# A change to a kernel

A Trainium2 kernel in raw Bass. Each change is traced through the code before it is run; then its result is given, and at the end why.

## The inputs

From the reference program:

~~~python
D_MODEL = 2048
BATCH = 1
SEQ = 256
DEPTH = 1
GRID_W = 64
CTX_LEN = 256
EPS = 1e-6
F32 = jnp.float32
SSD_D_INNER = 2048
SSD_HEADDIM = 64
SSD_HEADS = SSD_D_INNER // SSD_HEADDIM
SSD_GROUPS = 4
SSD_STATE = 128
SSD_CHUNK = 128
SSD_CONV = 5
SSD_GN = SSD_GROUPS * SSD_STATE
SSD_XBC = SSD_D_INNER + 2 * SSD_GN
HY_WIDTH = 2048
HY_ORDER = 2
HY_SHORT = 3
HY_EMB = 33
HY_BANDS = (HY_EMB - 1) // 2
HY_FILTER_HIDDEN = 64
HY_DECAY_TARGET = 1e-2
HY_FAST_DECAY_PCT = 0.3
HY_SLOW_DECAY_PCT = 1.5
N_BRANCH = 2
COL_Z = 0
COL_XBC = COL_Z + SSD_D_INNER
COL_DT = COL_XBC + SSD_XBC
COL_HY = COL_DT + 2 * SSD_HEADS
COL_GATE = COL_HY + (HY_ORDER + 1) * HY_WIDTH
IN_COLS = COL_GATE + N_BRANCH * D_MODEL
MOE_GROUPS = 4
MOE_PER_GROUP = 4
MOE_EXPERTS = MOE_GROUPS * MOE_PER_GROUP
MOE_HIDDEN = 512
MOE_TOPK = 2
kernel_name = 'hybrid_ssd_hyena_hmoe_dit_block'
~~~

The reference program's inputs, by name, type and shape:

~~~text
x: float32 [1, 256, 2048]
c: float32 [1, 2048]
ctx: float32 [1, 256, 2048]
c_ctx: float32 [2048]
ada_w: float32 [1, 2048, 12288]
ada_b: float32 [1, 12288]
norm1_g: float32 [1, 2048]
w_in: float32 [1, 2048, 15424]
ssd_conv_w: float32 [1, 5, 3072]
ssd_conv_b: float32 [1, 3072]
ssd_dt_bias: float32 [1, 2, 32]
ssd_a_log: float32 [1, 2, 32]
ssd_d: float32 [1, 32]
ssd_norm_g: float32 [1, 2048]
w_ssd_out: float32 [1, 2048, 2048]
hy_conv_w: float32 [1, 3, 6144]
hy_conv_b: float32 [1, 6144]
hy_f_w1: float32 [1, 33, 64]
hy_f_b1: float32 [1, 64]
hy_f_freq1: float32 [1, 64]
hy_f_w2: float32 [1, 64, 64]
hy_f_b2: float32 [1, 64]
hy_f_freq2: float32 [1, 64]
hy_f_w3: float32 [1, 64, 8192]
hy_bias: float32 [1, 2, 2048]
w_hy_out: float32 [1, 2048, 2048]
gate_b: float32 [1, 4096]
w_o: float32 [1, 2048, 2048]
norm2_g: float32 [1, 2048]
moe_w_rg: float32 [1, 2048, 4]
moe_b_rg: float32 [1, 4]
moe_w_re: float32 [1, 2048, 16]
moe_b_re: float32 [1, 16]
moe_w_gate: float32 [1, 16, 2048, 512]
moe_w_up: float32 [1, 16, 2048, 512]
moe_w_down: float32 [1, 16, 512, 2048]
final_g: float32 [2048]
~~~

## The kernel

This version passes the check below. Parts that the changes do not touch are left out, as marked.

~~~python
import math
from contextlib import ExitStack
import numpy as np
import concourse.bass as bass
from concourse import mybir
F32 = mybir.dt.float32
F32R = mybir.dt.float32r
ACT = mybir.ActivationFunctionType
ALU = mybir.AluOpType
AX_X = mybir.AxisListType.X
ds = bass.ds
P = 128
# ... lines 13 to 19 left out
HEADS, HDIM, GROUPS, STATE, CONV = 32, 64, 4, 128, 5
GH = HEADS // GROUPS
GC = GH * HDIM
# ... lines 23 to 48 left out
def shape_constants():
# ... lines 50 to 60 left out
    dec = np.stack([decay[o] for o in order], axis=1)
    dec[0, 3] = 0.0
# ... lines 63 to 69 left out
    fwd = np.stack([np.cos(even_re * at), np.cos(odd * at), np.sin(even_im * at), np.sin(odd * at)], axis=1)
# ... lines 71 to 78 left out
    return {"tri": as32(tri.transpose(1, 0, 2)), "feats": as32(feats.T), "decay": as32(dec),
            "fwd": as32(fwd), "spec": as32(spec), "idft": as32(inv),
            "slots": as32(np.tile(np.arange(P), (P, 1)))}
class Steps:
    def __init__(self, sem):
        self.sem, self.base, self.i, self.per, self.local = sem, 0, None, 0, 0
    def inc(self, ins):
        ins.then_inc(self.sem, 1)
        self.local += 1
        return self.at()
# ... lines 89 to 91 left out
    def own(self, eng, ins):
        eng.wait_ge(self.sem, self.inc(ins))
    def enter(self, i, per, start=0):
        self.base, self.local, self.i, self.per = self.base + self.local - start * per, 0, i, per
    def leave(self, end):
        assert self.local == self.per, (self.local, self.per)
        self.base, self.local, self.i = self.base + end * self.per, 0, None
# ... lines 99 to 147 left out
def build(nc, io, consts):
    ctx = ExitStack()
    with ctx:
        k = Box()
        addr = [(nc.sbuf_base + 63) // 64 * 64]
        end = nc.sbuf_usable_end
        def place(name, shape, dt=F32, at=None):
# ... lines 155 to 157 left out
            assert where + size <= end, (name, where + size - end)
# ... lines 159 to 170 left out
        k.own = Steps(sem("dve_own"))
        k.psum = [ctx.enter_context(nc.psum_tensor(f"bank{b}", [P, 512], F32)) for b in range(8)]
# ... lines 173 to 177 left out
        for part, name in enumerate(("h_hi", "h_lo")):
            start = k.where["h"][0] + part * 4 * 2 * KT * L
# ... lines 180 to 196 left out
        def ada_strips(pe, bank, j, w):
            kt = j // 2
            for n in range(2):
                strip = 2 * (j % 2) + n
                mm = pe.matmul(bank[32 * strip:32 * strip + 32, :], k.cpad[:, kt, :], w[:, 0, n * 512:(n + 1) * 512],
# ... lines 202 to 230 left out
        with nc.Block() as block:
# ... lines 232 to 265 left out
            def _(pe):
# ... lines 267 to 269 left out
                def ada(i, slabs):
                    for j in slabs:
                        st.wait_full(pe, i, 32, j)
                        ada_strips(pe, k.psum[i], j, st.slot(j, 1)).then_inc(s.raw_used, 1)
# ... lines 274 to 289 left out
                ada(0, range(16))
# ... lines 291 to 300 left out
                ada(0, range(16, 32))
# ... lines 302 to 306 left out
                for kt in range(KT):
                    ada(1, range(2 * kt, 2 * kt + 2))
# ... lines 309 to 313 left out
            def _(act):
# ... lines 315 to 320 left out
                for t in range(4):
                    if t:
                        act.wait_ge(own.sem, own.at())
                    own.inc(act.activation(junk[:], toks[:, t, :], ACT.Square,
# ... lines 325 to 342 left out
            def _(dve):
# ... lines 344 to 350 left out
                def sine_argument(bank, b, freq):
                    own.own(dve, dve.tensor_scalar(farg[:, 0, :], bank[:, 0:L], fvec[:, b:b + 1],
# ... lines 353 to 432 left out
        with nc.Block() as block:
# ... lines 434 to 598 left out
            def _(dve):
# ... lines 600 to 602 left out
                def conv(i, p, both):
# ... lines 604 to 609 left out
                    for c in range(2):
                        own.inc(dve.tensor_scalar(acc[:, c, 0:n], pad[:, c, 0:n], w(VEC_AT["ssd_conv_w"], c),
                                                  w(VEC_AT["ssd_conv_b"], c), ALU.mult, ALU.add))
                    for tap in range(1, CONV):
                        for c in range(2):
# ... lines 615 to 619 left out
                            own.inc(ins)
# ... lines 621 to 669 left out
                    dve.wait_ge(s.exps, 1)
                    own.own(dve, dve.tensor_tensor(ex[:, 2:6, :], ex[:, 2:6, :], dtr[:], ALU.mult))
                def body(i, first=False, last=False):
                    for j in range(4):
                        st.split_lo(dve, i, 8, j)
                        if first and j == 1:
                            step_lows()
                    if not first:
                        tokens(i - 1, 0)
                        conv(i - 1, 1, True)
                    else:
                        step_copy()
                    for j in range(4, 8):
                        st.split_lo(dve, i, 8, j)
                        if first and j == 5:
                            softplus()
                    if not first:
                        tokens(i - 1, 1)
                    conv(i, 0, not last)
                    if first:
                        decay_rest()
                body(0, first=True)
                with dve.Fori(1, 5) as i:
                    own.enter(i, 20, 1)
                    body(i)
                    own.leave(5)
                body(5, last=True)
                conv(5, 1, False)
        st.done += 48
        st.base += 48
        ch, cl = k.where["h_hi"][0] + 4 * KT * L, k.where["h_lo"][0] + 4 * KT * L
        k.y = place("y", [P, TT, D], at=ch)
        h0 = place("p3_h0", [P, 2, GC], at=cl)
        hin = place("p3_hin", [P, 2, GC], at=after("p3_h0"))
        cbm = place("p3_cbm", [P, TT, 2, P], at=after("p3_hin"))
        bg = place("p3_bg", [P, 4, P], at=after("p3_cbm"))
        spans0 = place("p3_spans0", [P, 2, 4, P], at=after("p3_bg"))
        hi0, lo0 = k.where["w_hi"][0], k.where["w_lo"][0]
        xsg = place("p3_xsg", [P, TT, GC], at=hi0)
        bgt = place("p3_bgt", [P, L], at=after("p3_xsg"))
        cgt = place("p3_cgt", [P, L], at=after("p3_bgt"))
        tmp = place("p3_tmp", [P, GC], at=after("p3_cgt"))
        dec = place("p3_dec", [P, 2, 4, P], at=after("p3_tmp"))
        mix = place("p3_mix", [P, 2, 2, 4, P], at=lo0)
        spans1 = place("p3_spans1", [P, 2, 4, P], at=after("p3_mix"))
        spans = [spans0, spans1]
        assert after("p3_dec") <= hi0 + 4 * 4 * SUB and after("p3_spans0") <= cl + 4 * KT * L
        xw = place("p3_xw", [P, 6, GC], at=after("wdt"))
        arow = place("p3_arow", [P, 512], at=hi0 + 3 * 4 * SUB)
        brow = place("p3_brow", [P, 512], at=after("p3_arow"))
        assert after("p3_brow") <= after("w_hi")
        s = Box()
        (s.ada_used, s.ada_row, s.ada_dma, s.ada_sum, s.ada_free, s.staged, s.cb, s.xw, s.states, s.hin, s.yoff, s.spans, s.spans_b,
         s.between, s.dec, s.mix, s.ydiag, s.ydone) = sems(
            "p3", "ada_used", "ada_row", "ada_dma", "ada_sum", "ada_free", "staged", "cb", "xw", "states", "hin", "yoff", "spans",
            "spans_b", "between", "dec", "mix", "ydiag", "ydone")
        ada_b = io["ada_b"][0:1, 2 * D:]
        ada_rows = nc.dram_tensor("ada_rows", (1, 4 * D), F32, kind="Internal").ap()
        k.ada_rows = ada_rows[0]
        with nc.Block() as block:
            @block.sync
            def _(sp):
                st.feed(sp, GROUPS, 32, lambda i, j: ada_src(i + 2, j), s.ada_used, lambda j: z_src(0, j))
            @block.gpsimd
            def _(pool):
                pool.memset(brow[:], 0.0).then_inc(s.ada_sum, 1)
                pool.wait_ge(s.ada_sum, 1)
                pool.sem_inc(s.ada_free, 1)
                with pool.Fori(0, GROUPS) as g:
                    pool.dma_start(brow[0:P:32, :], ada_b[:, ds(g * D, D)].rearrange("a (n c) -> (a n) c", n=4)
                                   ).then_inc(s.ada_dma, 16)
                    pool.wait_ge(s.ada_dma, g * 32 + 16)
                    pool.wait_ge(s.ada_row, g + 2)
                    pool.tensor_tensor(arow[:], arow[:], brow[:], ALU.add).then_inc(s.ada_sum, 1)
                    pool.wait_ge(s.ada_sum, g + 2)
                    pool.sem_inc(k.pool_turn, 1)
                    pool.dma_start(ada_rows[:, ds(g * D, D)].rearrange("a (n c) -> (a n) c", n=4), arow[0:P:32, :]
                                   ).then_inc(s.ada_dma, 16)
                    pool.wait_ge(s.ada_dma, g * 32 + 32)
                    pool.sem_inc(s.ada_free, 1)
# ... lines 750 to 768 stand in the diff
                            pe.matmul(k.psum[1 + d][:], bg[:, TT + t, :], xw[:, 2 * d + t, :],
# ... lines 770 to 789 stand in the diff
                    def within(z):
                        pe.wait_ge(s.mix, g * 4 + z + 1)
                        c, q = z // 2, z % 2
# ... lines 793 to 812 stand in the diff
                act.sem_inc(s.ada_row, 1)
                with act.Fori(0, GROUPS) as g:
                    act.wait_ge(s.ydone, g + 1)
                    act.activation(bgt[:], k.xbc_act[:, ds(g, 1), 0:L].rearrange("p a n -> p (a n)"), ACT.Copy)
                    act.activation(cgt[:], k.ct[:, ds(g, 1), :].rearrange("p a n -> p (a n)"),
                                   ACT.Copy).then_inc(s.staged, 1)
                    def spans_b(z):
                        if z >= 2:
                            act.wait_ge(s.between, g * 4 + z - 1)
                        for h in range(4):
                            col = 4 * (z % 2) + h + HEADS
                            ins = act.activation(spans[z % 2][:, 1, h, :], k.above, ACT.Copy,
                                                 scale=adr[:, z // 2, ds(g * GH + col, 1)])
                        ins.then_inc(s.spans_b, 1)
                    def decays(z):
# ... lines 828 to 834 stand in the diff
                    decays(0)
                    spans_b(2)
                    decays(1)
                    spans_b(3)
                    decays(2)
                    decays(3)
                    act.wait_ge(s.ada_used, g * 32 + 32)
                    act.wait_ge(s.ada_free, g + 1)
                    act.activation(arow[:], k.psum[0][:], ACT.Copy).then_inc(s.ada_row, 1)
            @block.vector
            def _(dve):
                own = k.own
                dve.sem_inc(s.ydone, 1)
                def heads(table, n, col, g):
                    return table[:, n, ds(g * GH + col, GH)].unsqueeze(2).to_broadcast([P, GH, HDIM])
                def by_head(a):
                    return a.rearrange("p (h n) -> p h n", h=GH)
                with dve.Fori(0, GROUPS) as g:
                    own.enter(g, 27)
                    dve.tensor_copy(bg[:], k.xb[:, :, ds(g * STATE + D, STATE)])
                    dve.tensor_copy(xsg[:], k.xb[:, 0:TT, ds(g * GC, GC)]).then_inc(s.staged, 1)
                    for d in range(2):
                        for t in range(TT):
                            own.inc(dve.tensor_tensor(by_head(xw[:, 2 * d + t, :]),
                                                      by_head(k.xb[:, TT + t, ds(g * GC, GC)]),
                                                      heads(ex, 4 + t, HEADS * d, g), ALU.mult))
                    for d in range(2):
                        ins = dve.tensor_tensor(by_head(xw[:, 4 + d, :]), by_head(k.xb[:, d, ds(g * GC, GC)]),
                                                heads(ex, 2 + d, HEADS * d, g), ALU.mult)
                        if d == 0:
                            own.inc(ins)
                    ins.then_inc(s.xw, 1)
                    def spans_f(z):
                        if z >= 2:
                            dve.wait_ge(s.between, g * 4 + z - 1)
                        for h in range(4):
                            ins = dve.tensor_scalar(spans[z % 2][:, 0, h, :], k.below,
                                                    adr[:, z // 2, ds(g * GH + 4 * (z % 2) + h, 1)], None, ALU.mult)
                        ins.then_inc(s.spans, 1)
                    spans_f(0)
                    spans_f(1)
                    dve.wait_ge(s.cb, g + 1)
                    for c in range(TT):
                        for d, table in ((0, k.upper), (1, k.lower)):
                            own.inc(dve.tensor_tensor(cbm[:, c, d, :], k.psum[5][:, c * P:(c + 1) * P],
                                                      table, ALU.mult))
                    dve.wait_ge(s.states, g + 1)
                    for d in range(2):
                        own.inc(dve.tensor_copy(h0[:, d, :], k.psum[1 + d][:]))
                    for d in range(2):
                        dve.wait_ge(own.sem, own.at(1))
                        own.inc(dve.tensor_tensor(by_head(hin[:, d, :]), by_head(h0[:, d, :]),
                                                  heads(ex, 6 + d, HEADS * d, g), ALU.mult))
                    for d in range(2):
                        dve.wait_ge(own.sem, own.at(1))
                        own.inc(dve.tensor_tensor(hin[:, d, :], hin[:, d, :], k.psum[3 + d][:], ALU.add))
                    dve.wait_ge(own.sem, own.at())
                    dve.sem_inc(s.hin, 1)
                    def mixing(z):
                        dve.wait_ge(s.dec, g * 4 + z + 1)
                        if z >= 2:
                            dve.wait_ge(s.ydiag, g * 4 + z - 1)
                        for h in range(4):
                            for d in range(2):
                                ins = dve.scalar_tensor_tensor(
                                    out=mix[:, z % 2, d, h, :], in0=dec[:, z % 2, h, :],
                                    scalar=dtr[:, z // 2, ds(g * GH + HEADS * d + 4 * (z % 2) + h, 1)],
                                    in1=cbm[:, z // 2, d, :], op0=ALU.mult, op1=ALU.mult)
                        ins.then_inc(s.mix, 1)
                    mixing(0)
                    spans_f(2)
# ... lines 906 to 912 stand in the diff
                                                       heads(ex, c, HEADS, g), ALU.mult))
                        own.own(dve, dve.tensor_tensor(y, y, tmp[:], ALU.add))
                        own.own(dve, dve.tensor_tensor(by_head(tmp[:]), by_head(xsg[:, c, :]), heads(bc, 4, 0, g),
                                                       ALU.mult))
                        own.own(dve, dve.tensor_tensor(y, y, tmp[:], ALU.add))
                    mixing(2)
                    mixing(3)
# ... lines 920 to 926 stand in the diff
        st.done += 128
        k.ys_hi = place("ys_hi", [P, KT, L], F32R, at=free)
        k.ys_lo = place("ys_lo", [P, KT, L], F32R, at=after("ys_hi"))
        low = after("ys_lo")
        gz = place("p4_gz", [P, TT, GC], at=low)
        sq = place("p4_sq", [P, GC], at=after("p4_gz"))
        full4 = place("p4_full", [P, 4, L], at=after("p4_sq"))
        nrm = place("p4_nrm", [P, 8], at=after("p4_full"))
        k.merged = place("merged", [P, KT, L], at=cl)
        z = Box()
        (z.gate, z.yz, z.sq, z.ms, z.root, z.scaled, z.turned, z.full, z.hi, z.lo, z.sig, z.kept, z.kept0) = sems(
            "p4", "gate", "yz", "sq", "ms", "root", "scaled", "turned", "full", "hi", "lo", "sig", "kept", "kept0")
        def gate_out_src(half, w_out):
            def src(i, j):
                if j < 4:
                    return w_in[:, 4 * j:4 * j + 4, ds(i * 256 + COL_GATE + half * D, 256)]
                return w_out[:, 4 * (j - 4):4 * (j - 4) + 4, ds(i * 256, 256)]
            return src
        w_ssd = wview(io["w_ssd_out"][0])
        def gate_src(g, q):
            return w_in[:, 4 * q:4 * q + 4, ds(g * 256 + COL_GATE, 256)]
        def ssd_out_src(b, q):
            return w_ssd[:, 4 * q:4 * q + 4, b * 256:(b + 1) * 256]
        def hy_src(j):
            i, part, b = j // 24, j % 24 // 8, j % 8
            return w_in[:, 4 * (b % 4):4 * (b % 4) + 4, ds(i * 512 + COL_HY + part * D + (b // 4) * 256, 256)]
        GATE0, OUT0, HY0, GATE1 = 32, 36, 68, 164
        def out_step(n):
            return ((0, 0), (0, 1), (0, 2), (1, 0), (1, 1), (1, 2), (0, 3), (1, 3))[n] if n < 8 else (n // 4, n % 4)
        def branch_src(i, n):
            if n < GATE0:
                return z_src(n // 8, n % 8)
            if n < OUT0:
                return gate_src(0, n - GATE0)
            if n < HY0:
                return ssd_out_src(*out_step(n - OUT0))
            if n < GATE1:
                return hy_src(n - HY0)
            return gate_src(1 + (n - GATE1) // 4, n % 4)
        hyo_src = gate_out_src(1, wview(io["w_hy_out"][0]))
        fwd = place("p6_fwd", [P, 4, P], at=ch)
        spec = place("p6_spec", [P, 4, P], at=after("p6_fwd"))
        idft = place("p6_idft", [P, 4, L], at=after("p6_spec"))
        decay = place("p6_decay", [P, 4, 512], at=after("p6_idft"))
        assert after("p6_decay") <= ch + 4 * KT * L
        brow = place("p6_brow", [1, 512], at=k.where["tri"][0] + 4 * P)
        w3 = place("p6_w3", [P, 512], at=k.where["cpad"][0])
        pad = place("p6_pad", [P, 2, XPAD], at=low)
        v = place("p6_v", [P, 4, L], at=after("p6_pad"))
        x1 = place("p6_x1", [P, 4, L], at=after("p6_v"))
        x2 = place("p6_x2", [P, 4, L], at=after("p6_x1"))
        fold = place("p6_fold", [P, 4, 2, P], at=after("p6_x2"))
        tok = place("p6_tok", [P, 2, 512], at=after("p6_fold"))
        hs = place("p6_hs", [P, 4, 512], at=after("p6_tok"))
        ktab = place("p6_ktab", [P, 4, 512], at=after("p6_hs"))
        s = Box()
        (s.zeroed, s.tables, s.w3, s.decay, s.padded, s.summed, s.conved, s.folded, s.turned,
         s.tcopied, s.hgen, s.hmul, s.nabs, s.nadd, s.nsum, s.bfly, s.kmm, s.kcopy, s.umm, s.prod, s.vmm,
         s.z2, s.full, s.hi, s.merged, s.pool) = sems(
            "p6", "zeroed", "tables", "w3", "decay", "padded", "summed", "conved", "folded",
            "turned", "tcopied", "hgen", "hmul", "nabs", "nadd", "nsum", "bfly", "kmm", "kcopy", "umm", "prod",
            "vmm", "z2", "full", "hi", "merged", "pool")
        w3_d = io["hy_f_w3"][0].rearrange("f (o b n) -> f o b n", o=2, b=2)
        LEAD = (CONV - HY_SHORT) // 2
        NB = 31
        def lanes(i):
            return 6 if i < 4 else 7
        with nc.Block() as block:
            @block.sync
            def _(sp):
                st.feed(sp, 1, 192, branch_src, st.lo_ready, lambda j: hyo_src(0, j))
            @block.gpsimd
            def _(pool):
                pool.wait_ge(z.lo, GROUPS)
                pool.memset(pad[:], 0.0).then_inc(s.zeroed, 1)
                def load_filter(n):
                    if n:
                        pool.wait_ge(s.bfly, n)
                    o = n % 2
                    cols = slice((n // 2) * 512, (n // 2) * 512 + 512)
# ... lines 1007 to 1031 left out
                pool.dma_start(fwd[:], consts["fwd"]).then_inc(s.tables, 16)
# ... lines 1033 to 1047 left out
            def _(pe):
# ... lines 1049 to 1104 left out
                def project(b):
# ... lines 1106 to 1109 left out
                    for q in range(4):
                        j = HY0 + 4 * b + q
                        pe.wait_ge(st.lo_ready, j + 1 + st.base)
                        for c in range(2):
                            bank = k.psum[2 * (b % 2) + c]
                            for kk in range(4 if b < 24 else 0):
                                kt = 4 * q + kk
                                cols = slice(c * P, (c + 1) * P)
                                mm = pe.matmul(bank[:], st.hi(j, 4)[:, kk, cols], h_both[:, :, 0, kt, :],
                                               start=(kt == 0), stop=False)
                                mm = pe.matmul(bank[:, 0:L], st.lo(j, 4)[:, kk, cols], k.h_hi[:, 0, kt, :],
# ... lines 1121 to 1154 left out
                def turn(n):
# ... lines 1156 to 1158 left out
                    for part in range(2):
                        for c in range(4):
                            tr = pe.transpose(k.psum[4 + part][:, c * P:(c + 1) * P], fold[:, c, part, :], k.ident)
                    tr.then_inc(s.turned, 1)
                def forward(n):
                    pe.wait_ge(s.tcopied, n + 1)
                    pe.wait_ge(s.kcopy, 4 * n + 4)
                    for m in range(4):
                        mm = pe.matmul(k.psum[4 + m][:], fwd[:, m, :], tok[:, m // 2, :], start=True, stop=True)
# ... lines 1168 to 1199 left out
            def _(act):
# ... lines 1201 to 1276 left out
                def keep_turned(n):
# ... lines 1278 to 1280 left out
                    for part in range(2):
                        ins = act.activation(tok[:, part, :], k.psum[4 + part][:], ACT.Copy)
# ... lines 1283 to 1312 left out
            def _(dve):
# ... lines 1314 to 1361 left out
                def conv(b):
                    i, part, half = b // 6, b % 6 // 2, b % 2
# ... lines 1364 to 1369 left out
                    if i and part == 0:
                        dve.wait_ge(s.folded, 2 * i - 1)
                    if i and part == 1:
                        dve.wait_ge(s.folded, 2 * i)
                    if i and part == 2:
                        dve.wait_ge(s.hi, i)
                    tile = i * 4 + part * KT + 2 * half
                    dst = (v, x1, x2)[part]
# ... lines 1378 to 1383 left out
                    for c in range(2):
                        own.inc(dve.tensor_scalar(out[c], tap(c, 0), w("hy_conv_w", c), w("hy_conv_b", c),
                                                  ALU.mult, ALU.add))
                    for t in (1, 2):
                        for c in range(2):
# ... lines 1389 to 1391 left out
                            if t == 1:
                                own.inc(ins)
# ... lines 1394 to 1410 left out
                def taps(n):
                    dve.wait_ge(s.nsum, n + 1)
                    own.inc(dve.tensor_tensor(brow[:], brow[:], k.psum[6][0:1, :], ALU.mult))
                    at = 40 + 4 * (n % 2)
                    own.inc(dve.reciprocal(k.small[:, at:at + 4], k.psum[7][:, 0:4]))
                    dve.wait_ge(own.sem, own.at())
                    own.own(dve, dve.tensor_tensor(hs[0:1, 0, :], hs[0:1, 0, :], brow[:], ALU.add))
                    own.inc(dve.tensor_tensor(ktab[:, 0:2, :], hs[:, 0::2, :], hs[:, 1::2, :], ALU.add))
# ... lines 1419 to 1421 left out
                def product(n):
# ... lines 1423 to 1428 left out
                    own.inc(dve.tensor_tensor(yim[0], im[0], kim[0], ALU.mult))
                    own.inc(dve.tensor_tensor(yre[0], re[0], kre[0], ALU.mult))
                    own.inc(dve.tensor_tensor(yre[1], re[1], kre[1], ALU.mult))
                    own.inc(dve.tensor_tensor(tb, im[1], kim[1], ALU.mult))
                    own.inc(dve.tensor_tensor(ta[0:R], re[0][0:R], kim[0][0:R], ALU.mult))
                    own.inc(dve.tensor_tensor(yim[1], re[1], kim[1], ALU.mult))
                    dve.wait_ge(own.sem, own.at(4))
                    own.inc(dve.tensor_tensor(yre[0][0:R], yre[0][0:R], yim[0][0:R], ALU.subtract))
                    dve.wait_ge(own.sem, own.at(3))
                    own.inc(dve.tensor_tensor(yre[1], yre[1], tb, ALU.subtract))
                    dve.wait_ge(own.sem, own.at(1))
                    own.inc(dve.tensor_tensor(yim[0][0:R], im[0][0:R], kre[0][0:R], ALU.mult))
                    dve.wait_ge(own.sem, own.at(1))
                    own.inc(dve.tensor_tensor(tb, im[1], kre[1], ALU.mult))
                    dve.wait_ge(own.sem, own.at(1))
                    own.inc(dve.tensor_tensor(yim[0][0:R], yim[0][0:R], ta[0:R], ALU.add))
                    dve.wait_ge(own.sem, own.at(1))
                    own.inc(dve.tensor_tensor(yim[1], yim[1], tb, ALU.add))
# ... lines 1447 to 1491 left out
        hh = k.where["h_hi"][0]
        mt_lo_at, gt1_at = hh, hh + 4 * KT * L
        gt1 = place("gt1", [P, D], at=hh)
# ... lines 1495 to 1532 left out
        first = nc.alloc_sbuf_tensor_at("first", [P, MG], mybir.dt.int32, offset=after("halves8"))
# ... lines 1534 to 1537 left out
        squares = place("squares", [P, TT, D], at=hh)
# ... lines 1539 to 1604 left out
        with nc.Block() as block:
# ... lines 1606 to 1646 left out
            def _(pe):
# ... lines 1648 to 1751 left out
                def project(e, slab, q, bank):
                    n = slab(e, q)
                    pe.wait_ge(st.lo_ready, n + 1 + st.base)
                    for kk in range(2):
                        kt = 2 * q + kk
                        w = (st.hi(n, 2)[:, kk, :], st.lo(n, 2)[:, kk, :])
                        if little(e):
                            mm = mm2(k.psum[bank][:], lt[:, kt, :], w, kt == 0, kt == KT - 1)
                            continue
                        for t in range(tiles_of(e)):
                            mm = mm3(pe, k.psum[bank + t][:], acts(e, kt, t), w, kt == 0, kt == KT - 1)
                    mm.then_inc(st.w_used, 1)
                def fold(bank, a):
                    for ft in range(4):
                        mm = pe.matmul(k.psum[bank][:, ft * SM:(ft + 1) * SM], sg[:, a, ft * P:(ft + 1) * P], halves8[:],
# ... lines 1767 to 2004 left out
            def _(dve):
# ... lines 2006 to 2228 left out
                def add_up(e, n):
# ... lines 2230 to 2238 left out
                    else:
                        for t in range(TT):
                            bank = k.psum[4 + 2 * (n % 2) + t]
                            if e:
                                ins = dve.tensor_tensor(k.macc[:, t, cols], bank[:], k.macc[:, t, cols], ALU.add)
                            else:
                                ins = dve.tensor_copy(k.macc[:, t, cols], bank[:])
# ... lines 2246 to 2361 left out
~~~

## The check

Each version is built for the chip and then run in the instruction-level simulator with its race detector on. The run must end, and the outputs must be finite and agree with the reference within bounds. A version can fail by a data race, a semaphore race, a deadlock, NaN or inf, wrong values, a read of memory that it has not written, or a refusal by the build. The simulator fills memory that was never written with NaN and refuses most reads of bytes that still belong to an earlier tile.

## Change 1, to the kernel above

~~~diff
--- before.py
+++ after.py
@@ -750,19 +750,19 @@
             @block.tensor
             def _(pe):
                 with pe.Fori(0, GROUPS) as g:
-                    def ada(part):
-                        if part == 0:
+                    def ada(first, end):
+                        if first == 0:
                             pe.wait_ge(s.ada_row, g + 1)
-                        for j in range(4 * part, 4 * part + 4):
+                        for j in range(2 * first, 2 * end):
                             st.wait_full(pe, g, 32, j)
                             ada_strips(pe, k.psum[0], j, st.slot(j, 1)).then_inc(s.ada_used, 1)
+                    ada(0, 2)
                     pe.wait_ge(s.staged, g * 2 + 2)
                     for c in range(TT):
                         mm = pe.matmul(k.psum[5][:, c * P:(c + 1) * P], bgt[:, c * P:(c + 1) * P],
                                        cgt[:, c * P:(c + 1) * P], start=True, stop=True)
                     mm.then_inc(s.cb, 1)
-                    ada(0)
-                    ada(1)
+                    ada(2, 4)
                     pe.wait_ge(s.xw, g + 1)
                     for d in range(2):
                         for t in range(TT):
@@ -770,20 +770,13 @@
                                       start=(t == 0), stop=(t == TT - 1))
                     pe.matmul(k.psum[3][:], bg[:, 0, :], xw[:, 4, :], start=True, stop=True)
                     pe.matmul(k.psum[4][:], bg[:, 1, :], xw[:, 5, :], start=True, stop=True).then_inc(s.states, 1)
-                    ada(2)
-                    ada(3)
-                    pe.wait_ge(s.hin, g + 1)
-                    for bank, c, state in ((5, 0, h0[:, 0, :]), (6, 0, hin[:, 1, :]), (7, 1, hin[:, 0, :]),
-                                           (1, 1, h0[:, 1, :])):
-                        mm = pe.matmul(k.psum[bank][:], cgt[:, c * P:(c + 1) * P], state, start=True, stop=True)
-                    mm.then_inc(s.yoff, 1)
                     def between(z):
                         pe.wait_ge(s.spans, g * 4 + z + 1)
                         pe.wait_ge(s.spans_b, g * 4 + z + 1)
                         if z >= 2:
                             pe.wait_ge(s.dec, g * 4 + z - 1)
                         for h in range(4):
-                            o = k.psum[2 + z % 2][:, h * P:(h + 1) * P]
+                            o = k.psum[6 + z % 2][:, h * P:(h + 1) * P]
                             pe.matmul(o, spans[z % 2][:, 0, h, :], k.upper, start=True, stop=False)
                             mm = pe.matmul(o, spans[z % 2][:, 1, h, :], k.lower, start=False, stop=True)
                         mm.then_inc(s.between, 1)
@@ -793,20 +786,30 @@
                         for h in range(4):
                             hh = (q * 4 + h) * HDIM
                             for d in range(2):
-                                mm = pe.matmul(k.psum[4 + c][:, hh:hh + HDIM], mix[:, z % 2, d, h, :],
+                                mm = pe.matmul(k.psum[5 - 4 * c][:, hh:hh + HDIM], mix[:, z % 2, d, h, :],
                                                xsg[:, c, hh:hh + HDIM], start=(d == 0), stop=(d == 1))
                         mm.then_inc(s.ydiag, 1)
+                    def carried():
+                        pe.wait_ge(s.hin, g + 1)
+                        for bank, c, state in ((1, 0, h0[:, 0, :]), (2, 0, hin[:, 1, :]), (3, 1, hin[:, 0, :]),
+                                               (4, 1, h0[:, 1, :])):
+                            mm = pe.matmul(k.psum[bank][:], cgt[:, c * P:(c + 1) * P], state, start=True, stop=True)
+                        mm.then_inc(s.yoff, 1)
                     between(0)
+                    ada(4, 5)
                     between(1)
-                    ada(4)
+                    ada(5, 6)
+                    carried()
+                    ada(6, 8)
                     within(0)
                     between(2)
-                    ada(5)
+                    ada(8, 10)
                     within(1)
+                    ada(10, 11)
                     between(3)
-                    ada(6)
+                    ada(11, 13)
                     within(2)
-                    ada(7)
+                    ada(13, 16)
                     within(3)
             @block.scalar
             def _(act):
@@ -828,7 +831,7 @@
                         act.wait_ge(s.between, g * 4 + z + 1)
                         if z >= 2:
                             act.wait_ge(s.mix, g * 4 + z - 1)
-                        act.activation(dec[:, z % 2, :, :].rearrange("p h n -> p (h n)"), k.psum[2 + z % 2][:],
+                        act.activation(dec[:, z % 2, :, :].rearrange("p h n -> p (h n)"), k.psum[6 + z % 2][:],
                                        ACT.Exp).then_inc(s.dec, 1)
                     spans_b(0)
                     spans_b(1)
@@ -906,7 +909,7 @@
                     mixing(1)
                     spans_f(3)
                     dve.wait_ge(s.yoff, g + 1)
-                    for c, fwd, bwd in ((0, 5, 6), (1, 7, 1)):
+                    for c, fwd, bwd in ((0, 1, 2), (1, 3, 4)):
                         y = k.y[:, c, ds(g * GC, GC)]
                         own.inc(dve.tensor_tensor(by_head(y), by_head(k.psum[fwd][:]), heads(ex, c, 0, g), ALU.mult))
                         own.own(dve, dve.tensor_tensor(by_head(tmp[:]), by_head(k.psum[bwd][:]),
@@ -920,7 +923,7 @@
                     for c in range(TT):
                         y = k.y[:, c, ds(g * GC, GC)]
                         dve.wait_ge(s.ydiag, g * 4 + 2 * c + 2)
-                        own.inc(dve.tensor_tensor(y, y, k.psum[4 + c][:], ALU.add))
+                        own.inc(dve.tensor_tensor(y, y, k.psum[5 - 4 * c][:], ALU.add))
                     dve.wait_ge(own.sem, own.at())
                     dve.sem_inc(s.ydone, 1)
                     own.leave(GROUPS)
~~~

### Trace

Step 1, the diff in order.
- PE `ada(part)` becomes `ada(first, end)`, slabs `2*first` to `2*end - 1`. It touches bank 0, `ada_row` and `ada_used`.
- `ada(0, 2)` moves ahead of the `staged` wait and the bank 5 `cb` matmuls; `ada(2, 4)` follows them.
- The `hin` wait and the four carried-state matmuls leave their place after `states`.
- `between(z)` writes bank 6 + z%2 instead of 2 + z%2.
- `within(z)` writes bank `5 - 4*c` (5, then 1) instead of 4, 5.
- `carried()` holds the moved matmuls with banks 1, 2, 3, 4; it runs after `between(1)`.
- ACT `decays` reads bank 6 + z%2.
- DVE combines banks (1, 2) and (3, 4), and adds `5 - 4*c` at the end.

Step 2, slab ranges. (0,2) gives 0..3, (2,4) gives 4..7, (4,5) gives 8,9, (5,6) gives 10,11, (6,8) gives 12..15, (8,10) gives 16..19, (10,11) gives 20,21, (11,13) gives 22..25, (13,16) gives 26..31. That is 32 slabs, each once and in order. `ada_used` therefore ends trip g at 32g+32, which is the value ACT awaits. The test `first == 0` is true only for the first call, so `ada_row >= g+1` is awaited once per trip.

Step 3, the early `ada(0, 2)`. Can it overwrite bank 0 before ACT copies the previous result? ACT does `act.activation(arow[:], k.psum[0][:], ACT.Copy).then_inc(s.ada_row, 1)` at the end of a trip. After the initial increment, trip g=0 needs 1, g=1 needs 2 and g=3 needs 4, the last being the copy of trip 2. The wait orders the write after the read. That copy needs PE slabs of trip g-1, pool's `ada_free`, and ACT's own earlier steps, none of which belongs to PE's trip g. No cycle arises from the move.

Step 4, bank 5 at `cb`. Its last reader in trip g-1 is the DVE final add for c=0. After it come `dve.wait_ge(own.sem, own.at())` and `dve.sem_inc(s.ydone, 1)`. ACT waits `ydone >= g+1` before its `staged` increment, and PE waits `staged >= 2g+2`. For g=1 that is 4: two increments from each engine. DVE cannot supply a third before PE passes, because it waits `cb >= g+1` inside the trip. Ordered.

Step 5, banks 1 to 4 at `states`. Bank 1 was last read by the c=1 final add, banks 2 to 4 by the combining operations. All are followed by own waits in trip g-1, and PE now waits `xw >= g+1`, which DVE increments later. Ordered.

Step 6, carried into banks 1 to 4. DVE copies banks 1 and 2 to `h0`, then adds banks 3 and 4 into `hin`; `dve.wait_ge(own.sem, own.at())` precedes `dve.sem_inc(s.hin, 1)`. `carried()` waits `hin >= g+1`, so all four reads have completed and `h0`/`hin` are written. Its operands map as before: c=0 forward `h0[0]` to bank 1, backward `hin[1]` to 2; c=1 forward `hin[0]` to 3, backward `h0[1]` to 4. DVE uses `(0, 1, 2), (1, 3, 4)`, which matches.

Step 7, banks 6 and 7. For z=0,1 `between` has no `dec` wait. Could ACT's `decays(2)` or `decays(3)` of trip g-1 still be reading? DVE `mixing(3)` waited `dec >= 4(g-1)+4` in trip g-1, and PE's `xw >= g+1` follows that in DVE order. At g=1 this means dec 4 was reached before xw 2. For z=2,3 the wait is `dec >= 4g+1` and `4g+2`, the completed reads of the same bank. Closed by the `dec` wait in `mixing`. Nothing else uses 6 or 7 in this block after the change.

Step 8, bank 5 in `within(0)`. It held `cb` until DVE formed `cbm`. Those reads precede the full own wait before `hin`, and PE passed `hin` in `carried()`. During `within(0)` and `within(1)` DVE reads banks 1 to 4, so no bank is shared. The final add for c=0 waits `ydiag >= 4g+2`, meaning both halves of bank 5 are complete; PE is then on banks 0, 1 or 7.

Step 9, bank 1 in `within(2)`. Can it overwrite the carried result DVE still needs? PE waits `mix >= 4g+3`, signalled by `mixing(2)`, which comes after the whole combining loop. The bank 1 read is counted by `own.inc`, and the next `own.own` waits past it. The final read of bank 1 waits `ydiag >= 4g+4`, after which PE writes only bank 0 until `staged`. Closed.

Step 10, accumulation bits. In `within` each head's d=0 and d=1 matmuls are adjacent, so the bank-wide clear by a start, as the Trainium skill states in "PSUM — Partial Sum Buffer", hits no open group. The same holds for the pairs in `between`. Bank 0's long accumulation shares no bank with the interleaved work. The flag line of `ada_strips` is left out, but slab order within bank 0 is unchanged.

Step 11, progress. `between(0)` and `between(1)` need `spans` 4g+2 and `spans_b` 4g+2; DVE issues `spans_f(0..1)` before waiting `cb`, and ACT issues its pair after `staged`. `carried` needs `hin`, which needs `cb` and `states`, both issued already. DVE then takes `mixing(0)` (dec 1, between 1), `spans_f(2)` (between 1), `mixing(1)`, `spans_f(3)` (between 2), `yoff`. PE supplied `yoff` before `within(0)`. `between(2)` gets spans 3 and dec 1; `within(1)` gets mix 2; `between(3)` gets spans 4 and dec 2. `mixing(2)` needs dec 3, where ACT needs between 3 and mix 1. `within(2)` needs mix 3, `within(3)` mix 4, with ydiag 2 given by `within(1)`. Every trip drains.

Step 12, SBUF reuse. `cgt` and `bgt` are rewritten only after `ydone`, which follows DVE's `yoff` wait, so later `carried` reads are safe. `h0` and `hin` are rewritten after the same DVE wait. `xsg` is rewritten after `ydiag >= 4g+4`. `bg` and `xw` reads ended before `states`.

Step 13, block entry. On g=0 `ada(0, 2)` touches bank 0 without the `staged` wait, though still after ACT's initial `ada_row`. Whether a block end joins all engines is in no printed line, but the new `place` calls already reuse the memory of the preceding block with DVE and pool writing at once, so nothing shown turns this into a fault.

Step 14, weighing. No fault was found. The riskiest new access is `within(2)` writing bank 1, which also carries states and the carried product; `pe.wait_ge(s.mix, g * 4 + z + 1)` closes it. The bank renaming agrees on PE, ACT and DVE. The version should pass.

Verdict before the run: it passes the check (chance of passing: 93 in 100).

### Result

The version passed the check. It also gave the right result on a Trainium2 chip.

## Why change 1 passed

A near version failed with a data race:

~~~text
PsumBankConflict: PSUM bank conflict (core 0): DVE READ(bank2) and the earlier PE WRITE(bank2) both use PSUM bank 2, partitions 0-31, and nothing orders them: the earlier instruction is PE instruction #1531 and engine DVE is only synchronized with PE instructions through #1523.
Prior Instruction I-2836 :  PE Matmult out=[dt.float32@bank2_set+384:[[512, 128], [1, 128]]] in=[dt.float32@tri_53_set+256:[[768, 128], [1, 128]], dt.float32@p3_spans0_2385_set+896:[[1024, 128], [1, 128]]] start_tensor_calc=False stop_tensor_calc=True tile_size=(128, 128) tile_position=(0, 0)  update:S[p3_between]++1
[cut]
~~~

From that version to this one (the hunks that bear on the fault; one other is left out):

~~~diff
--- before.py
+++ after.py
@@ -787,11 +787,11 @@
                             hh = (q * 4 + h) * HDIM
                             for d in range(2):
-                                mm = pe.matmul(k.psum[4 + c][:, hh:hh + HDIM], mix[:, z % 2, d, h, :],
+                                mm = pe.matmul(k.psum[5 - 4 * c][:, hh:hh + HDIM], mix[:, z % 2, d, h, :],
                                                xsg[:, c, hh:hh + HDIM], start=(d == 0), stop=(d == 1))
                         mm.then_inc(s.ydiag, 1)
                     def carried():
                         pe.wait_ge(s.hin, g + 1)
-                        for bank, c, state in ((5, 0, h0[:, 0, :]), (6, 0, hin[:, 1, :]), (7, 1, hin[:, 0, :]),
-                                               (1, 1, h0[:, 1, :])):
+                        for bank, c, state in ((1, 0, h0[:, 0, :]), (2, 0, hin[:, 1, :]), (3, 1, hin[:, 0, :]),
+                                               (4, 1, h0[:, 1, :])):
                             mm = pe.matmul(k.psum[bank][:], cgt[:, c * P:(c + 1) * P], state, start=True, stop=True)
                         mm.then_inc(s.yoff, 1)
@@ -832,5 +832,5 @@
                         if z >= 2:
                             act.wait_ge(s.mix, g * 4 + z - 1)
-                        act.activation(dec[:, z % 2, :, :].rearrange("p h n -> p (h n)"), k.psum[2 + z % 2][:],
+                        act.activation(dec[:, z % 2, :, :].rearrange("p h n -> p (h n)"), k.psum[6 + z % 2][:],
                                        ACT.Exp).then_inc(s.dec, 1)
                     spans_b(0)
@@ -910,5 +910,5 @@
                     spans_f(3)
                     dve.wait_ge(s.yoff, g + 1)
-                    for c, fwd, bwd in ((0, 5, 6), (1, 7, 1)):
+                    for c, fwd, bwd in ((0, 1, 2), (1, 3, 4)):
                         y = k.y[:, c, ds(g * GC, GC)]
                         own.inc(dve.tensor_tensor(by_head(y), by_head(k.psum[fwd][:]), heads(ex, c, 0, g), ALU.mult))
@@ -924,5 +924,5 @@
                         y = k.y[:, c, ds(g * GC, GC)]
                         dve.wait_ge(s.ydiag, g * 4 + 2 * c + 2)
-                        own.inc(dve.tensor_tensor(y, y, k.psum[4 + c][:], ALU.add))
+                        own.inc(dve.tensor_tensor(y, y, k.psum[5 - 4 * c][:], ALU.add))
                     dve.wait_ge(own.sem, own.at())
                     dve.sem_inc(s.ydone, 1)
~~~

The delicate point is that `between(0)` and `between(1)` now run before `carried()`, so they no longer stand behind `pe.wait_ge(s.hin, g + 1)`. DVE may still be reading banks 1 to 4 then: `h0[:, d, :], k.psum[1 + d][:]` and `k.psum[3 + d][:]`. The line that holds is `o = k.psum[6 + z % 2][:, h * P:(h + 1) * P]`, with ACT reading the same banks in `decays`.

The near version kept `2 + z % 2`. Its message names a PE write at `bank2_set+384` from `p3_spans0`, updating `p3_between`: head 3 of an even z. PE #1531 is eight past #1523, the length of one `between`, so the pair is likely `between(0)` and DVE's copy of bank 2, with #1523 the last `states` matmul. Before the change, the `hin` wait stood ahead of `between(0)`.

The other renamings follow. `carried()` takes banks 1 to 4, free once `hin` is signalled. `within` takes 5 and then 1, so `within(0)` misses the banks that DVE is combining. The message gives the rule: one bank and partition group, two engines, nothing ordering them. The Trainium skill's page "PSUM — Partial Sum Buffer" calls such simultaneous access a hardware error.

The trace in hindsight. The forecast was right. Steps 6 and 7 decide it: `hin` follows DVE's four state reads of banks 1 to 4, and banks 6 and 7 serve only `between` and `decays`. Steps 8 and 9 correctly cover `within` on banks 5 and 1. Step 14 calls `within(2)` on bank 1 the riskiest access; the near run shows that the early `between` against DVE's state reads was the closer danger, which step 7 closes only through "Nothing else uses 6 or 7". Step 10 partly rests on the left-out flag line of `ada_strips`, and step 13 on an inference about block entry. The pass on the simulator and the chip showed no fault from either.

To carry over. When matmuls are moved ahead of a semaphore wait, list which PSUM banks the other engines still read until that wait, and check that the moved matmuls write none of them. Then check that writer and reader name the same new banks.
